# A change to a kernel

A Trainium2 kernel in raw Bass. Each change is traced through the code before it is run; then its result is given, and at the end why.

## The inputs

From the reference program:

~~~python
D_MODEL = 1024
BATCH = 1
SEQ = 256
DEPTH = 1
HEAD_DIM = 64
BRANCH_WIDTH = D_MODEL // 2
N_BRANCHES = 4
N_HEADS = BRANCH_WIDTH // HEAD_DIM
SSM_HEADS = N_HEADS
SSM_GROUPS = 2
SSM_STATE = 128
SSM_CONV = 4
SSM_CHUNK = 256
SSM_BC = SSM_GROUPS * SSM_STATE
SSM_CONV_DIM = BRANCH_WIDTH + 2 * SSM_BC
MOBA_BLOCK = 256
MOBA_TOPK = 3
MOBA_Q_CHUNK = 64
FOX_Q_BLOCK = 128
SWA_WINDOW = 128
SWA_KV_HEADS = 2
REL_BUCKETS = 32
REL_MAX_EXACT = REL_BUCKETS // 2
REL_MAX_DISTANCE = 1024
N_BIAS_HEADS = 2 * N_HEADS
D_FF = 256 * math.ceil(8 * D_MODEL / 3 / 256)
NORM_EPS = 1e-6
SPLIT_SIZES = (
    BRANCH_WIDTH,
    SSM_CONV_DIM,
    SSM_HEADS,
    3 * BRANCH_WIDTH,
    3 * BRANCH_WIDTH,
    N_HEADS,
    BRANCH_WIDTH,
    2 * SWA_KV_HEADS * HEAD_DIM,
    N_BRANCHES * D_MODEL,
)
D_IN_PROJ = sum(SPLIT_SIZES)
SPLIT_POINTS = [int(v) for v in np.cumsum(SPLIT_SIZES)[:-1]]
DEPTH_2 = 2
N_MIXERS = 2
HG_HEADS = 8
HG_DK = D_MODEL // HG_HEADS
HG_CHUNK = 64
def setup_inputs(seed=0):
    out = dict(first_inputs(seed))
    for name, value in second_inputs(seed + 1).items():
        if name != "x":
            out[name + "_2"] = value
    return out
def setup_inputs(seed=0):
    import zlib
    import numpy as np
    out = dict(_drawn_inputs(seed))
    spreads = {}
    factors = {'conv_b': 3.041,
     'sinks': 2.7,
     'norm_mix_2': 2.747,
     'norm_ffn_2': 3.103,
     'norm_final_2': 8.113,
     'hgrn_lb_2': 7.265,
     'hgrn_norm_2': 4.163,
     'lru_conv_b_2': 8.106,
     'lru_ba_2': 64.0,
     'lru_bx_2': 60.647}
    for name, (base, spread) in spreads.items():
        noise = np.random.default_rng([zlib.crc32(name.encode()), seed]).standard_normal(out[name].shape)
        drawn = base * np.exp(spread * noise) if base else spread * noise
        out[name] = jnp.asarray(drawn.astype(out[name].dtype))
    for name, factor in factors.items():
        out[name] = (out[name] * factor).astype(out[name].dtype)
    return out
~~~

## The kernel

This version passes the check below. Parts that the changes do not touch are left out, as marked.

~~~python
import math
from contextlib import ExitStack
import numpy as np
import concourse.bass as bass
from concourse import mybir
f32 = mybir.dt.float32
f32r = mybir.dt.float32r
i32 = mybir.dt.int32
ACT = mybir.ActivationFunctionType
ALU = mybir.AluOpType
D = 1024
FF = 2816
EPS = 1e-6
NEG = -1e30
LEVELS = [64, 32, 16, 8, 4, 2, 1]
NS = 3
UC = 2048
def shape_constants():
    idx = np.arange(384)
    dist = 255 - idx
    d = np.maximum(dist, 1).astype(np.float32)
    large = 16 + (np.log(d / np.float32(16)) / np.float32(math.log(64)) * np.float32(16)).astype(np.int32)
    large = np.minimum(large, 31)
    bucket = np.where(dist < 16, np.maximum(dist, 0), large)
    oh = np.zeros((34, 384), np.float32)
    oh[bucket, idx] = 1.0
    oh[:, dist < 0] = 0.0
    oh[32] = np.where(dist < 0, NEG, 0.0)
    oh[33] = np.where((dist < 0) | (dist >= 128), NEG, 0.0)
    hsel = np.zeros((2, 16), np.float32)
    hsel[0, :8] = 1.0
    hsel[1, 8:] = 1.0
    s = np.arange(128)[:, None]
    t = np.arange(128)[None, :]
    masks = [((s // (2 * m) == t // (2 * m)) & (s % (2 * m) < m) & (t % (2 * m) >= m)) for m in LEVELS]
    masks.append(s == t)
    lev = np.stack(masks, axis=1).astype(np.int32)
    return oh, hsel, np.ascontiguousarray(lev)
class Waits:
    def __init__(self, engine):
        self.engine = engine
        self.passed = {}
    def wait_ge(self, sem, value):
        if self.passed.get(sem.name, 0) < value:
            self.passed[sem.name] = value
            self.engine.wait_ge(sem, value)
class Own:
    def __init__(self, sem):
        self.sem = sem
        self.n = 0
    def mark(self, instruction):
        self.n += 1
        instruction.then_inc(self.sem, 1)
        return (self.sem, self.n)
def build(nc, a):
    V, A, G, T, S = nc.vector, nc.scalar, nc.gpsimd, nc.tensor, nc.sync
    vq, aq, gq, tq, sq = Waits(V), Waits(A), Waits(G), Waits(T), Waits(S)
    with ExitStack() as root:
        def sem(name):
            return root.enter_context(nc.semaphore(name))
        def sbuf(ctx, name, shape, dt=f32):
            return ctx.enter_context(nc.sbuf_tensor(name, shape, dt))
        raw = sbuf(root, "raw", [128, NS, UC])
        whi = sbuf(root, "whi", [128, NS, UC], f32r)
        wlo = sbuf(root, "wlo", [128, NS, UC], f32r)
        x = sbuf(root, "x_sb", [128, 2, D])
        hn = sbuf(root, "hn", [128, 2, D])
        shifted = ExitStack()
        eh = sbuf(shifted, "eh", [128, 8, 256], f32r)
        el = sbuf(shifted, "el", [128, 8, 256], f32r)
        shifted.close()
        sbuf(root, "gap_hh", [128, 24])
        hh = sbuf(root, "hh", [128, 8, 256], f32r)
        hl = sbuf(root, "hl", [128, 8, 256], f32r)
        wrow = sbuf(root, "wrow", [128, 2, D])
        ident = sbuf(root, "ident", [128, 128])
        vec = sbuf(root, "vec", [128, 128])
        st = sbuf(root, "st", [128, 24])
        diag = sbuf(root, "diag", [128, 2, 128])
        half = sbuf(root, "half", [128, 16])
        sbuf(root, "gap_stage", [128, 64])
        banks = [root.enter_context(nc.psum_tensor(f"bank{i}", [128, 512], f32)) for i in range(8)]
        mix = ExitStack()
        gate = sbuf(mix, "gate", [128, 2, 8, 256])
        sbuf(mix, "gap_bh", [128, 16])
        early = ExitStack()
        decs = sbuf(early, "decs", [128, 8, 384])
        early.close()
        bh = sbuf(mix, "bh", [128, 2, 4, 256], f32r)
        bl = sbuf(mix, "bl", [128, 2, 4, 256], f32r)
        area = sbuf(mix, "area", [128, 7200])
        qkv0 = sbuf(mix, "qkv0", [128, 3072])
        cb = sbuf(mix, "cb", [128, 2, 384])
        ring = sbuf(mix, "ring", [128, 3, 2, 384])
        tri = sbuf(mix, "tri", [128, 256])
        wfox = sbuf(mix, "wfox", [128, 3, 384])
        rates = sbuf(mix, "rates", [128, 2, 16])
        sums = sbuf(mix, "sums", [16, 256])
        dtf = sbuf(mix, "dtf", [128, 5, 2, 16])
        am = sbuf(mix, "am", [128, 2, 2, 8])
        sm = sbuf(mix, "sm", [128, 4, 2, 2])
        prow = sbuf(mix, "prow", [128, 40])
        dv = sbuf(mix, "dv", [128, 2, 128])
        mix.close()
        ffn = []
        for f in range(3):
            ctx = ExitStack()
            ffn.append((sbuf(ctx, f"gh_{f}", [128, 22, 256], f32r), sbuf(ctx, f"gl_{f}", [128, 22, 256], f32r),
                        sbuf(ctx, f"sg_{f}", [128, 2, 512]), sbuf(ctx, f"bc_f{f}", [128, 256])))
            ctx.close()
        hg = ExitStack()
        qT = sbuf(hg, "qT", [128, 8, 256])
        kT = sbuf(hg, "kT", [128, 8, 256])
        fT = sbuf(hg, "fT", [128, 8, 256])
        tot = sbuf(hg, "tot", [128, 4, 512])
        Ss = sbuf(hg, "Ss", [128, 16, 128])
        S01 = sbuf(hg, "S01", [128, 8, 128])
        vt = sbuf(hg, "vt", [128, 2, 1024])
        sgt = sbuf(hg, "sgt", [128, 2, 1024])
        og = sbuf(hg, "og", [128, 2, 1024])
        lev = sbuf(hg, "lev", [128, 8, 128], i32)
        nw = sbuf(hg, "nw", [128, 128])
        mstat = sbuf(hg, "mstat", [128, 16])
        bc_hg = sbuf(hg, "bc_hg", [128, 256])
        hg.close()
        lr = ExitStack()
        up = sbuf(lr, "up", [128, 8, 259])
        uc = sbuf(lr, "uc", [128, 8, 256])
        sbuf(lr, "gap_ch", [128, 104])
        ch = sbuf(lr, "ch", [128, 8, 256], f32r)
        cl = sbuf(lr, "cl", [128, 8, 256], f32r)
        rg = sbuf(lr, "rg", [128, 8, 256])
        ig = sbuf(lr, "ig", [128, 8, 256])
        aT = sbuf(lr, "aT", [128, 8, 256])
        th = sbuf(lr, "th", [128, 8, 256])
        yg = sbuf(lr, "yg", [128, 8, 256])
        bc_lr = sbuf(lr, "bc_lr", [128, 256])
        gw = sbuf(lr, "gw", [128, 2, 4, 512])
        lr.close()
        def two(ap):
            return ap.rearrange("p (k t) -> p k t", k=2)
        vrows = area[0:120, 6176:6304]
        rb = ring[0:34, 2, :, :].rearrange("p s n -> p (s n)")
        xbc = area[:, 0:8 * 259].rearrange("p (c n) -> p c n", n=259)
        xbs = area[:, 2080:2080 + 2048].rearrange("p (c n) -> p c n", n=256)
        xst = area[:, 4128:5152].rearrange("p (t n) -> p t n", n=512)
        xdt = area[:, 5152:6176].rearrange("p (t n) -> p t n", n=512)
        zs = area[:, 6176:7200].rearrange("p (t n) -> p t n", n=512)
        ym = area[:, 0:1024].rearrange("p (t n) -> p t n", n=512)
        wmoba = area[:, 3072:5120].rearrange("p (h n) -> p h n", n=256)
        wswa = area[:, 5120:7168].rearrange("p (h n) -> p h n", n=256)
        acc = hn[:, :, :].rearrange("p t n -> p (t n)").rearrange("p (c n) -> p c n", n=256)
        cst = hn[:, 0, 0:40].rearrange("p (i n) -> p i n", n=8)
        l0, l1, lam = vec[:, 104:112], vec[:, 112:120], vec[:, 96:104]
        bias16 = prow[:, 0:16].rearrange("p (o n) -> p o n", o=1).broadcast_to([128, 2, 16])
        dsk = prow[:, 24:32].rearrange("p (h o) -> p h o", o=1).broadcast_to([128, 8, 64])
        sinks = prow[:, 32:40]
        ae, nac = am[:, 0, 0, :], am[:, 1, :, :]
        aa = rates[:, :, 0:8]
        hn_flat = hn[:, :, :].rearrange("p t n -> p (t n)")
        dec_rows = [decs[:, 0:5, :], decs[:, 5:8, :]]
        fox_rows = [hn_flat[:, 0:1920].rearrange("p (h n) -> p h n", n=384), wfox[:, :, :]]
        def head_rows(rows, h):
            return rows[0][:, h, :] if h < 5 else rows[1][:, h - 5, :]
        lb, ilb = l0, l1
        def qkv(base):
            return (base[:, 0:1024].rearrange("p (c n) -> p c n", n=256),
                    base[:, 1024:2048].rearrange("p (c n) -> p c n", n=256),
                    base[:, 2048:3072].rearrange("p (t n) -> p t n", n=512))
        cq, ck, cv = qkv(qkv0)
        bq, bk, bv = qkv(area)
        dq, dk, _ = qkv(qkv0)
        units = []
        unit_at = {}
        def unit(key, pieces, kc, n):
            unit_at[key] = len(units)
            units.append((pieces, kc, n))
        def cols(key, w, n0, n, kc=8, k0=0):
            unit(key, [(0, n, w[k0 * 128:(k0 + kc) * 128, n0:n0 + n].rearrange("(c p) n -> p c n", p=128))], kc, n)
        w_in = a["w_in"][0]
        BRANCH = [0, 2, 1, 3]
        def two_k(key, w, n0):
            cols((*key, 0), w, n0, 512, 4, 0)
            cols((*key, 1), w, n0, 512, 4, 4)
        def gate_units(i, js=range(4)):
            for j in js:
                cols(("gate", i, j), w_in, 5392 + BRANCH[i] * 1024 + j * 256, 256)
        def branch_units(i):
            for j in range(2):
                cols(("br", i, j), a["w_branch"][0, BRANCH[i]], j * 512, 512, 4)
        def out_units(key, w):
            for j in range(4):
                cols((key, j), w, 0, 1024, 2, 2 * j)
        def ffn_units(f, wg, g0, wu, u0, wd):
            for j in range(11):
                cols(("g", f, j), wg, g0 + j * 256, 256)
                cols(("u", f, j), wu, u0 + j * 256, 256)
            for j in range(11):
                cols(("down", f, j), wd, 0, 1024, 2, 2 * j)
        for j in range(4):
            cols(("xbc", j), w_in, 512 + j * 256, 256)
        unit(("dtf",), [(0, 8, w_in[:, 1536:1544].rearrange("(c p) n -> p c n", p=128)),
                        (8, 8, w_in[:, 4616:4624].rearrange("(c p) n -> p c n", p=128)),
                        (16, 128, w_in[:, 5264:5392].rearrange("(c p) n -> p c n", p=128))], 8, 144)
        two_k(("z",), w_in, 0)
        for j in range(4):
            cols(("c", j), w_in, 3080 + j * 256, 256)
        two_k(("cv",), w_in, 3080 + 1024)
        gate_units(0)
        gate_units(1, (0, 1))
        for j in range(4):
            cols(("b", j), w_in, 1544 + j * 256, 256)
        two_k(("bv",), w_in, 1544 + 1024)
        gate_units(1, (2, 3))
        branch_units(0)
        for j in range(2):
            cols(("d", j), w_in, 4624 + j * 256, 256)
        cols(("dk",), w_in, 5136, 128)
        branch_units(1)
        gate_units(2)
        branch_units(2)
        gate_units(3)
        branch_units(3)
        out_units("wo", a["w_out"][0])
        ffn_units(0, a["w_ffn_gate"][0], 0, a["w_ffn_up"][0], 0, a["w_ffn_down"][0])
        hw = a["hgrn_w_in_2"][0]
        for j in range(4):
            cols(("hf", j), hw, 1024 + j * 256, 256)
            cols(("hq", j), hw, j * 256, 256)
        for j in range(2):
            two_k(("hv", j), hw, 2048 + j * 512)
            two_k(("hg", j), hw, 3072 + j * 512)
        out_units("ho", a["hgrn_w_out_2"][0])
        fi, fo = a["ffn_w_in_2"], a["ffn_w_out_2"]
        ffn_units(1, fi[0], 0, fi[0], FF, fo[0])
        lw = a["lru_w_in_2"][0]
        for j in range(4):
            cols(("lu", j), lw, 1024 + 256 * j, 256)
        cols(("ly", 0), lw, 0, 256)
        cols(("ly", 1), lw, 256, 256)
        cols(("ly", 2), lw, 512, 256)
        cols(("ly", 3), lw, 768, 256)
        out_units("lo", a["lru_w_out_2"][0])
        ffn_units(2, fi[1], 0, fi[1], FF, fo[1])
        NU = len(units)
        raw_value, loads = [], [0] * NS
        for j, (pieces, _, _) in enumerate(units):
            loads[j % NS] += 16 * len(pieces)
            raw_value.append(loads[j % NS])
        light = [(unit_at["g", f, 0] + 2, unit_at["g", f, 0] + 31) for f in range(3)]
        def on_pool(j, h):
            return h == 1 and any(u0 <= j < u1 for u0, u1 in light)
        def half_of(t, j, h):
            _, kc, n = units[j]
            return t[:, j % NS, :].rearrange("p (c n) -> p c n", c=kc)[:, kc // 2 * h:kc // 2 * h + kc // 2, 0:n]
        def whole(t, j):
            _, kc, n = units[j]
            return t[:, j % NS, :].rearrange("p (c n) -> p c n", c=kc)[:, :, 0:n]
        s_raw = [[sem(f"raw_landed{q}{h}") for h in range(2)] for q in range(NS)]
        s_hi = [[sem(f"whi_set{q}{h}") for h in range(2)] for q in range(NS)]
        s_lo = [[sem(f"wlo_set{q}{h}") for h in range(2)] for q in range(NS)]
        s_full = [sem(f"bank_full{b}") for b in range(8)]
        s_evac = [sem(f"bank_evacuated{b}") for b in range(8)]
        s_x = [sem("x_landed0"), sem("x_landed1")]
        s_row = [sem("row_even_landed"), sem("row_odd_landed"), sem("row_first_landed")]
        s_rowb, s_cols = sem("first_row_spread"), sem("columns_landed")
        s_small, s_u, s_w, s_hgw, s_out = (sem(n) for n in ("small_landed", "u_stored", "windows_landed", "hgrn_consts_landed", "out_stored"))
        s_const = sem("constants_set")
        s_hn, s_var, s_pow, s_diag = sem("hn_set"), sem("variance_set"), sem("rsqrt_set"), sem("factor_spread")
        s_hh, s_hlm = sem("hh_set"), sem("hl_mixed_set")
        s_conv0, s_conv, s_xbs = sem("conv_first_tap"), sem("conv_set"), sem("xbs_set")
        s_arg, s_exp, s_vec = sem("exp_argument_set"), sem("exp_set"), sem("vec_done")
        s_a = sem("decay_rate_set")
        s_xdt, s_dec, s_m = sem("xdt_set"), sem("mamba_decay_set"), sem("mamba_scores_set")
        s_sums, s_masked, s_copies = sem("sums_stored"), sem("sums_masked"), sem("u_copied")
        s_spread = [sem("decay_sums_spread"), sem("fox_sums_spread")]
        s_ymz, s_ysq, s_yn, s_bt = sem("ym_gated"), sem("ym_squared"), sem("ym_normed"), sem("bh_set")
        s_nm, s_pe, s_pn = sem("score_max_set"), sem("probabilities_set"), sem("probabilities_normed")
        s_acc, s_dk = sem("acc_added"), sem("keys_doubled")
        s_silu, s_gh, s_gl = sem("silu_set"), sem("gh_set"), sem("gl_set")
        s_dve, s_act, s_pool = sem("dve_own"), sem("act_own"), sem("pool_own")
# ... lines 282 to 292 left out
        def turn(key, b, fills=1):
            fills_of[b] += fills
            turns[key] = (b, evacuations[b], fills_of[b])
            evacuations[b] += 1
            return b
        def free(key):
            b, n, _ = turns[key]
            return s_evac[b], n
        def full(*key):
            b, _, n = turns[key]
            return s_full[b], n
        def evac(*key):
            b, n, _ = turns[key]
            return s_evac[b], n + 1
        def bank_of(*key):
            return banks[turns[key][0]]
        used = {}
        def row_ready(i):
            return (s_row[2], 16) if i == 0 else (s_row[i % 2], 16 * ((i + 1) // 2 if i % 2 else i // 2))
        rows = [a["norm_mix"][0], a["ssm_norm_w"][0], a["norm_ffn"][0], a["norm_final"], a["norm_mix_2"][0], a["norm_ffn_2"][0],
                a["norm_mix_2"][1], a["norm_ffn_2"][1], a["norm_final_2"]]
        def row_in(i):
            n = rows[i].shape[0]
            return wrow[:, i % 2, 0:n], rows[i].rearrange("(o n) -> o n", o=1).broadcast_to([128, n])
        def hh_set(e, k):
            return s_hh, 4 * e + (2 + k // 4 if e == 0 else k // 2) + 1
        def hl_set(e, k):
            if e == 1:
                return s_hlm, k // 2 + 1
            return evac("tr", e, 2 + k // 4) if e == 0 else evac("tr", e, k // 2)
        VAR = {k: i + 1 for i, k in enumerate(
            [("n", 0, 0), ("n", 0, 1), ("ssm", 0), ("ssm", 1), ("n", 2, 0), ("n", 2, 1), ("first", 0), ("first", 1), ("n", 3, 0), ("n", 3, 1)]
            + [("o", g2, tt) for g2 in range(2) for tt in range(2)] + [("n", e, t) for e in (5, 6, 7, 8) for t in range(2)])}
        HN = {e: 4 * i for i, e in enumerate((0, 2, 3, 5, 6, 7, 8))}
        def hn_set(e, i):
            return s_hn, HN[e] + i + 1
        CONST = {k: i + 1 for i, k in enumerate(["ident", "ones", "half", "pad", "tri"])}
        def const(name):
            return s_const, CONST[name]
        PAIRS = [(n, hp) for n in (1, 2, 3) for hp in range(4)]
        FILLS = [([("gate", 1, 0)], [("gate", 1, 1)]), ([("ym",), ("b", 0)], [("b", 1)]), ([("b", 2)], [("b", 3)]),
# ... lines 334 to 337 left out
        ATT = {1: (cq, ck, lambda h, t: cv[:, t, 64 * h:64 * h + 64], lambda h: h // 2, lambda h: head_rows(fox_rows, h), 1),
               2: (bq, bk, lambda h, t: bv[:, t, 64 * h:64 * h + 64], lambda h: h // 2, lambda h: wmoba[:, h, :], 0),
               3: (dq, dk, lambda h, t: dv[:, t, 64 * (h // 4):64 * (h // 4) + 64], lambda h: h // 4, lambda h: wswa[:, h, :], 1)}
        def at(n, h):
            return 8 * (n - 1) + h + 1
        TOT = {2: 0, 4: 256, 8: 384, 16: 448, 32: 480, 64: 496}
        def totals(j, m):
            return fT[:, 2 * j:2 * j + 2, :].rearrange("p k t -> p (k t)") if m == 1 else tot[:, j, TOT[m]:TOT[m] + 512 // m]
        def hi_set(j, h):
            return s_hi[j % NS][h], j // NS + 1
        def lo_set(j, h):
            return s_lo[j % NS][h], j // NS + 1
        COL = {0: 4, 2: 6, 3: 4, 5: 6, 6: 4, 7: 6, 8: 10}
        SPREAD = {e: 2 * i for i, e in enumerate((2, 3, 5, 6, 7))}
        ROW = {0: 0, 2: 2, 3: 4, 5: 5, 6: 6, 7: 7, 8: 8}
        def factor(e, t):
            return st[:, COL[e] + t:COL[e] + t + 1]
        at_level, level_no, LEVEL = [0] * 4, {}, {}
        def advance(key, pairs):
            for j in pairs:
                if at_level[j] < 9:
                    LEVEL.setdefault(key, []).append((j, at_level[j]))
                    level_no[j, at_level[j]] = len(level_no) + 1
                    at_level[j] += 1
# ... lines 362 to 372 left out
        def evacuated(*key):
            return s_evac[turns[key][0]]
        def halves_of(by_token):
            return [[(s, i) if by_token else (i, s) for i in range(2)] for s in range(2)]
        def tensor_program():
            rotation, rot_banks, side = [0], [[0, 1, 2]], [0]
            def next_bank():
                rotation[0] += 1
                return rot_banks[0][(rotation[0] - 1) % len(rot_banks[0])]
# ... lines 382 to 419 left out
            def of_norm(e):
                return (lambda k: hh_set(e, k)), (lambda k: hl_set(e, k))
            def project_columns(key, e, between=None):
                j = unit_at[key]
                b = turn(("col", *key), next_bank())
                tq.wait_ge(*free(("col", *key)))
                for m in range(units[j][2] // 128):
                    t = still(banks[b][:, 256 * m:256 * m + 256], j, m, hh, hl, range(8), *of_norm(e))
                    if between is not None and m == 0:
                        between()
                t.then_inc(s_full[b], 1)
                used[j, 0] = used[j, 1] = full("col", *key)
# ... lines 432 to 446 left out
            def transposes(c, e):
                for n in range(2):
                    b = turn(("tr", e, 2 * c + n), 4 + 2 * n + c)
                    for k in range(2):
                        for t in range(2):
                            col = 512 * c + 256 * n + 128 * k
                            tq.wait_ge(*hn_set(e, 2 * c + t))
                            tq.wait_ge(*free(("tr", e, 2 * c + n)))
                            tok = T.transpose(banks[b][:, 256 * k + 128 * t:256 * k + 128 * t + 128], hn[:, t, col:col + 128], ident[:, :])
                    tok.then_inc(s_full[b], 1)
            def spread_factors(e):
                turn(("fac", e), 4)
                tq.wait_ge(s_diag, SPREAD[e] + 2)
                tq.wait_ge(*free(("fac", e)))
                for t in range(2):
                    tok = T.matmul(banks[4][:, 128 * t:128 * t + 128], diag[:, t, :], ident[:, :], start=True, stop=True)
                tok.then_inc(s_full[4], 1)
# ... lines 464 to 546 left out
            def turn_columns():
                turn(("vec",), 6)
                tq.wait_ge(s_cols, 128)
                tq.wait_ge(*const("ident"))
                tq.wait_ge(*free(("vec",)))
                T.transpose(banks[6][:, 0:120], vrows, ident[0:120, 0:120]).then_inc(s_full[6], 1)
# ... lines 553 to 596 left out
            def mamba_out(h):
                c, mt = slice(64 * h, 64 * h + 64), head_rows(dec_rows, h)
                if h == 0:
                    turn(("y", 0), 6, 0)
                    turn(("y", 1), 7, 8)
                    tq.wait_ge(*free(("y", 0)))
                    tq.wait_ge(*free(("y", 1)))
                tq.wait_ge(s_xdt, 2)
                tq.wait_ge(s_m, h + 1)
                T.matmul(banks[6][:, c], mt[:, 0:128], xdt[:, 0, c], start=True, stop=True)
                T.matmul(banks[7][:, c], mt[:, 128:256], xdt[:, 0, c], start=True, stop=False)
                T.matmul(banks[7][:, c], mt[:, 256:384], xdt[:, 1, c], start=False, stop=True).then_inc(s_full[7], 1)
# ... lines 609 to 612 left out
            def branch(i, j):
                u = unit_at["br", i, j]
                for half_ in range(2):
                    b = turn(("br", i, j, half_), next_bank())
                    tq.wait_ge(*free(("br", i, j, half_)))
                    for m in range(2):
                        def ready(k):
                            return evac("ym", 1) if i == 0 else evac("o", i, 3)
                        tok = still(banks[b][:, 256 * m:256 * m + 256], u, 2 * half_ + m, bh[:, i % 2, :, :], bl[:, i % 2, :, :],
                                    range(4), ready, ready)
                    tok.then_inc(s_full[b], 1)
                used[u, 0] = used[u, 1] = full("br", i, j, 1)
# ... lines 625 to 662 left out
            def turned(n, hp):
                for h in (2 * hp, 2 * hp + 1):
                    b = turn(("pt", n, h), 3 if h % 2 else 6)
                    tq.wait_ge(s_pn, at(n, h))
                    tq.wait_ge(*free(("pt", n, h)))
                    for c in range(3):
                        tok = T.transpose(banks[b][:, 128 * c:128 * c + 128], ring[:, 1, h % 2, 128 * c:128 * c + 128], ident[:, :])
                    tok.then_inc(s_full[b], 1)
# ... lines 671 to 699 left out
            def feed_forward(f, e, e2):
                project_pair([("g", f, 0), ("u", f, 0)], e)
                for j in range(1, 11):
                    project_columns(("g", f, j), e)
                    project_columns(("u", f, j), e)
                gh, gl = ffn[f][0:2]
                add_product(("down", f), 11, gh, gl, lambda k: (s_gh, 11 * f + k // 2 + 1), lambda k: (s_gl, 11 * f + k // 2 + 1),
                            e2, e2 == 8)
# ... lines 708 to 727 left out
            def levels(*key):
                for j, i in LEVEL.get(key, []):
                    level(j, i)
# ... lines 731 to 748 left out
            def turn_outputs(cs):
                for c in cs:
                    b = turn(("tr", 4, c), 6 + c if c < 2 else c - 2)
                    tq.wait_ge(*free(("tr", 4, c)))
                    for t in range(2):
                        tq.wait_ge(*evac("oo", c // 2, t))
                        for k in range(2):
                            tok = T.transpose(banks[b][:, 256 * k + 128 * t:256 * k + 128 * t + 128],
                                              og[:, t, 256 * c + 128 * k:256 * c + 128 * k + 128], ident[:, :])
                    tok.then_inc(s_full[b], 1)
# ... lines 759 to 764 left out
            def behind(name, g2, part):
                levels(name, g2, part)
                if (name, g2, part) == ("hv", 1, 0):
                    outputs(0)
# ... lines 769 to 776 left out
            def lru_gates(h):
                tq.wait_ge(s_gw, 128)
                for i in range(2):
                    for n in (2 * h, 2 * h + 1):
                        b = turn(("lg", i, n), next_bank())
                        tq.wait_ge(s_conv, 8 + 2 * n + 2)
                        tq.wait_ge(*free(("lg", i, n)))
                        for dd in range(2):
                            c, out = slice(256 * i + 128 * dd, 256 * i + 128 * dd + 128), banks[b][:, 256 * dd:256 * dd + 256]
                            for k in (2 * n, 2 * n + 1):
                                tok = T.matmul(out, gw[:, h, k - 4 * h, c], uc[:, k, :], start=k == 2 * n, stop=k == 2 * n + 1)
                        tok.then_inc(s_full[b], 1)
# ... lines 789 to 803 left out
            def split(j, h):
                if j >= NU or (j, h) in done:
                    return
                done.add((j, h))
                aq.wait_ge(s_raw[j % NS][h], raw_value[j])
                if j >= NS:
                    aq.wait_ge(*used[j - NS, h])
                A.activation(half_of(whi, j, h), half_of(raw, j, h), ACT.Copy).then_inc(s_hi[j % NS][h], 1)
            def split_to(j):
                for i in range(j + 1):
                    split(i, 0)
                    split(i, 1)
            def use(key, ahead=NS - 1):
                split_to(unit_at[key] + ahead)
            def columns(key, dst, func, scale=1.0):
                use(key)
                b = bank_of("col", *key)
                aq.wait_ge(*full("col", *key))
                A.activation(dst, two(b[:, :]), func, scale=scale).then_inc(evacuated("col", *key), 1)
            def tokens(key, dst, func, scale=(1.0, 1.0)):
                use((*key, 0))
                use((*key, 1))
                for t in range(2):
                    aq.wait_ge(*full("tok", *key, t))
                    A.activation(dst[:, t, :], bank_of("tok", *key, t)[:, :], func, scale=scale[t]).then_inc(evacuated("tok", *key, t), 1)
            def square(e, t, c):
                aq.wait_ge(*free(("sq", e, t, c)))
                A.activation(bank_of("sq", e, t, c)[:, :], x[:, t, 512 * c:512 * c + 512], ACT.Square, scale=1.0 / 32,
                             accum_out=st[:, 2 * t + c:2 * t + c + 1]).then_inc(evacuated("sq", e, t, c), 1)
            def turned(c, e):
                for n in range(2):
                    q = 2 * c + n
                    aq.wait_ge(*full("tr", e, q))
                    A.activation(hh[:, 2 * q:2 * q + 2, :], two(bank_of("tr", e, q)[:, :]), ACT.Copy).then_inc(s_hh, 1)
            def project_pair(keys, e, bc, evacs):
                j = unit_at[keys[0]]
                turned(1, e)
                split(j + 1, 1)
                split_to(j + 2)
                aq.wait_ge(*full("fac", e))
                A.activation(bc[:, :], banks[4][:, 0:256], ACT.Copy).then_inc(evacuated("fac", e), 1)
                split(j + 3, 0)
                evacs[0]()
                split(j + 3, 1)
                evacs[1]()
# ... lines 849 to 883 left out
            def conv_first(dst, src, c, w0, b0, ready, first_set):
                aq.wait_ge(*ready)
                A.activation(dst, src[:, c, 0:256], ACT.Identity, scale=vec[:, w0 + c:w0 + c + 1],
                             bias=vec[:, b0 + c:b0 + c + 1]).then_inc(first_set, 1)
# ... lines 888 to 920 left out
            def gate_columns(i, j):
                if i >= 2 and j == 0:
                    aq.wait_ge(*(evac("br", 0, 1, 1) if i == 2 else (s_acc, 4)))
                columns(("gate", i, j), gate[:, i % 2, 2 * j:2 * j + 2, :], ACT.Tanh, 0.5)
# ... lines 925 to 935 left out
            def branch(i, j):
                use(("br", i, j))
# ... lines 938 to 963 left out
            def turned_out(i):
                n, hp = PAIRS[i]
                for h in (2 * hp, 2 * hp + 1):
                    aq.wait_ge(*full("pt", n, h))
                    aq.wait_ge(s_u, 16)
                    if i > 0:
                        aq.wait_ge(*full("o", *PAIRS[i - 1]))
                    A.activation(ring[:, 2, h % 2, :], bank_of("pt", n, h)[:, 0:384], ACT.Copy).then_inc(evacuated("pt", n, h), 1)
# ... lines 972 to 986 left out
            def values_out(i):
                n, hp = PAIRS[i]
                aq.wait_ge(*full("o", n, hp))
                if n > 1:
                    aq.wait_ge(*full("br", n - 2, 1, 1))
                A.activation(bh[:, ATT[n][5], hp, :], banks[7][:, 0:256], ACT.Copy).then_inc(s_bt, 1)
# ... lines 993 to 1013 left out
                def gate_of(j):
                    aq.wait_ge(*evac("col", "g", f, j))
                    A.activation(sg[:, j % 2, :], sg[:, j % 2, :], ACT.Silu).then_inc(s_silu, 1)
                def up_of(j):
                    aq.wait_ge(*evac("col", "u", f, j))
                    A.activation(gh[:, 2 * j:2 * j + 2, :], two(sg[:, j % 2, :]), ACT.Copy).then_inc(s_gh, 1)
# ... lines 1020 to 1033 left out
            def f_of(j):
                sl = slice(2 * j, 2 * j + 2)
                aq.wait_ge(*evac("col", "hf", j))
                A.activation(kT[:, sl, :], fT[:, sl, :], ACT.Sigmoid, scale=-1.0)
                A.activation(fT[:, sl, :], fT[:, sl, :], ACT.Sigmoid).then_inc(s_fsig, 1)
            def q_of(j):
                qj = qT[:, 2 * j:2 * j + 2, :]
                aq.wait_ge(*evac("col", "hq", j))
                A.activation(qj, qj, ACT.Silu).then_inc(s_q0, 1)
            def levels(*key):
                for j, i in LEVEL.get(key, []):
                    if i == 8:
                        aq.wait_ge(*full("lev", j, 8))
                        A.activation(S01[:, 2 * j:2 * j + 2, :], bank_of("lev", j, 8)[:, 0:256].rearrange("p (h t) -> p h t", h=2),
                                     ACT.Copy).then_inc(evacuated("lev", j, 8), 1)
# ... lines 1049 to 1063 left out
            def outputs(g2):
                for tt in range(2):
                    aq.wait_ge(*full("oo", g2, tt))
                    for i in range(4):
                        t = A.activation(hn[:, tt, 512 * g2 + 128 * i:512 * g2 + 128 * i + 128], bank_of("oo", g2, tt)[:, 128 * i:128 * i + 128],
                                         ACT.Square, accum_out=mstat[:, 8 * tt + 4 * g2 + i:8 * tt + 4 * g2 + i + 1])
                    t.then_inc(s_osq, 1)
            def turn_outputs(cs):
                for c in cs:
                    aq.wait_ge(*full("tr", 4, c))
                    aq.wait_ge(*used[unit_at["hg", 1, 1], 1])
                    A.activation(eh[:, 2 * c:2 * c + 2, :], two(bank_of("tr", 4, c)[:, :]), ACT.Copy).then_inc(s_hh, 1)
# ... lines 1076 to 1091 left out
            def conv_start(j):
                for c in (2 * j, 2 * j + 1):
                    conv_first(uc[:, c, :], up, c, 40, 72, evac("col", "lu", j), s_conv0)
            def lru_gates(h):
                for i, (dst, b0) in enumerate(((ig, 88), (rg, 80))):
                    for n in (2 * h, 2 * h + 1):
                        aq.wait_ge(*full("lg", i, n))
                        for dd in range(2):
                            c = 2 * n + dd
                            t = A.activation(dst[:, c, :], bank_of("lg", i, n)[:, 256 * dd:256 * dd + 256], ACT.Sigmoid,
                                             bias=vec[:, b0 + c:b0 + c + 1])
                        t.then_inc(evacuated("lg", i, n), 1)
            def tangents(h):
                for c in range(4 * h, 4 * h + 4):
                    aq.wait_ge(*evac("lg", 1, c // 2))
                    A.activation(th[:, c, :], rg[:, c, :], ACT.Tanh, scale=vec[:, 120 + c:121 + c])
            def decays(h):
                for c in range(4 * h, 4 * h + 4):
                    A.activation(aT[:, c, :], rg[:, c, :], ACT.Exp, scale=vec[:, 96 + c:97 + c]).then_inc(s_aa, 1)
            def root_of(n):
                sl = slice(2 * n, 2 * n + 2)
                aq.wait_ge(s_tr, n + 1)
                A.activation(rg[:, sl, :], rg[:, sl, :], ACT.Sqrt).then_inc(s_root, 1)
            def gelu(n):
                sl = slice(2 * n, 2 * n + 2)
                aq.wait_ge(*evac("col", "ly", n))
                A.activation(yg[:, sl, :], yg[:, sl, :], ACT.Gelu_apprx_tanh).then_inc(s_gel, 1)
            def gated(n):
                sl = slice(2 * n, 2 * n + 2)
                aq.wait_ge(s_gy, n + 1)
                A.activation(ch[:, sl, :], yg[:, sl, :], ACT.Copy).then_inc(s_uch, 1)
# ... lines 1123 to 1155 left out
            def split(j, h):
                if j >= NU or (j, h) in done:
                    return
                done.add((j, h))
                if on_pool(j, h):
                    return
                vq.wait_ge(*hi_set(j, h))
                V.tensor_tensor(half_of(wlo, j, h), half_of(raw, j, h), half_of(whi, j, h).bitcast(f32), ALU.subtract).then_inc(s_lo[j % NS][h], 1)
            def split_to(j):
                for i in range(j + 1):
                    split(i, 0)
                    split(i, 1)
            def use(key, ahead=NS - 1):
                split_to(unit_at[key] + ahead)
            def by_row(e, t, c, row):
                h = slice(512 * c, 512 * c + 512)
                V.tensor_tensor(hn[:, t, h], x[:, t, h], wrow[:, row % 2, h], ALU.mult).then_inc(s_hn, 1)
            def mean_of(name, e, t, c):
                col = 2 * t
                vq.wait_ge(*evac("sq", e, t, c))
                V.tensor_scalar(name, st[:, col:col + 1], st[:, col + 1:col + 2], EPS, ALU.add, ALU.add).then_inc(s_var, 1)
            def turned(c, e):
                for n in range(2):
                    q = 2 * c + n
                    sl = slice(2 * q, 2 * q + 2)
                    vq.wait_ge(*hh_set(e, 2 * q))
                    V.tensor_tensor(hl[:, sl, :], two(bank_of("tr", e, q)[:, :]), hh[:, sl, :].bitcast(f32),
                                    ALU.subtract).then_inc(evacuated("tr", e, q), 1)
            def spread_factor(e):
                for t in range(2):
                    vq.wait_ge(s_pow, VAR["n", e, t])
                    V.tensor_copy(diag[:, t, :], factor(e, t).broadcast_to([128, 128])).then_inc(s_diag, 1)
            def project_pair(keys, e, evacs):
                j = unit_at[keys[0]]
                turned(1, e)
                split(j + 1, 1)
                spread_factor(e)
                split_to(j + 2)
                split(j + 3, 0)
                evacs[0]()
                split(j + 3, 1)
                evacs[1]()
            def scaled(dst, key, e, bc):
                vq.wait_ge(*full("col", *key))
                vq.wait_ge(*evac("fac", e))
                V.tensor_tensor(dst, two(bank_of("col", *key)[:, :]), bc[:, :].rearrange("p (o t) -> p o t", o=1).broadcast_to([128, 2, 256]),
                                ALU.mult).then_inc(evacuated("col", *key), 1)
# ... lines 1203 to 1256 left out
            def normed(t, c):
                h = slice(512 * c, 512 * c + 512)
                vq.wait_ge(s_x[t], 16)
                vq.wait_ge(s_rowb, c + 1)
                vq.wait_ge(s_pow, VAR["n", 0, t])
                V.scalar_tensor_tensor(hn[:, t, h], x[:, t, h], factor(0, t), banks[2 + c][:, :], ALU.mult, ALU.mult).then_inc(s_hn, 1)
            def square(t):
                vq.wait_ge(s_x[t], 16)
                half_ = x[:, t, 512:1024]
                squared[t] = own.mark(V.tensor_tensor_reduce(out=hn[:, t, 512:1024], in0=half_, in1=half_, op0=ALU.mult, op1=ALU.add,
                                                             scale=1.0, scalar=0.0, accum_out=st[:, 2 * t + 1:2 * t + 2]))
            def mean(t):
                vq.wait_ge(*squared[t])
                m = own.mark(V.tensor_scalar(st[:, 2 * t + 1:2 * t + 2], st[:, 2 * t + 1:2 * t + 2], 1.0 / 1024, EPS, ALU.mult, ALU.add))
                vq.wait_ge(*evac("sq", 0, t, 0))
                vq.wait_ge(*m)
                V.tensor_scalar(factor(0, t), st[:, 2 * t:2 * t + 1], st[:, 2 * t + 1:2 * t + 2], None, ALU.add).then_inc(s_var, 1)
# ... lines 1274 to 1290 left out
            def conv_taps(dst, src, c, w0, n):
                vq.wait_ge(s_conv0, n)
                for k in (1, 2):
                    m = own.mark(V.scalar_tensor_tensor(dst, src[:, c, k:k + 256], vec[:, w0 + 8 * k + c:w0 + 8 * k + c + 1], dst, ALU.mult, ALU.add))
                    vq.wait_ge(*m)
                V.scalar_tensor_tensor(dst, src[:, c, 3:259], vec[:, w0 + 24 + c:w0 + 25 + c], dst, ALU.mult, ALU.add).then_inc(s_conv, 1)
# ... lines 1297 to 1309 left out
            def softplus_begin(y, tmp):
                V.scalar_tensor_tensor(tmp[0], y, -1.0, y, ALU.mult, ALU.min).then_inc(s_arg, 1)
            def softplus_ratio(tmp):
                e, z, q, p = tmp
                vq.wait_ge(*own.mark(V.tensor_scalar(z, e, 2.0, None, ALU.add)))
                vq.wait_ge(*own.mark(V.reciprocal(z, z)))
                vq.wait_ge(*own.mark(V.tensor_tensor(z, z, e, ALU.mult)))
                vq.wait_ge(*own.mark(V.tensor_tensor(q, z, z, ALU.mult)))
                return own.mark(V.tensor_scalar(p, q, 1.0 / 17.0, None, ALU.mult))
            def softplus_series(tmp, ks, before):
                e, z, q, p = tmp
                vq.wait_ge(*before)
                for k in ks:
                    before = own.mark(V.scalar_tensor_tensor(p, p, 1.0 / k, q, ALU.add, ALU.mult))
                    vq.wait_ge(*before)
                return before
            def softplus_end(y, tmp, before):
                e, z, q, p = tmp
                vq.wait_ge(*before)
                vq.wait_ge(*own.mark(V.scalar_tensor_tensor(p, p, 1.0, z, ALU.add, ALU.mult)))
                vq.wait_ge(*own.mark(V.tensor_scalar(e, y, 0.0, None, ALU.max)))
                return own.mark(V.scalar_tensor_tensor(e, p, 2.0, e, ALU.mult, ALU.add))
# ... lines 1332 to 1434 left out
            def normalise(i):
                n, hp = PAIRS[i]
                for h in (2 * hp, 2 * hp + 1):
                    s = h % 2
                    pr, su, rc = ring[:, 1, s, :], sm[:, 2, s, :], sm[:, 3, s, :]
                    vq.wait_ge(s_pe, at(n, h))
                    if n == 3:
                        vq.wait_ge(*own.mark(V.tensor_tensor(su, su, rc, ALU.add)))
                    vq.wait_ge(*own.mark(V.reciprocal(rc, su)))
                    V.tensor_scalar(pr[:, 0:128], pr[:, 0:128], rc[:, 0:1], None, ALU.mult)
                    V.tensor_scalar(pr[:, 128:384], pr[:, 128:384], rc[:, 1:2], None, ALU.mult).then_inc(s_pn, 1)
            def values_rest(i):
                n, hp = PAIRS[i]
                slot = ATT[n][5]
                vq.wait_ge(s_bt, 2 + 4 * (n - 1) + hp + 1)
                V.tensor_tensor(bl[:, slot, hp, :], banks[7][:, 0:256], bh[:, slot, hp, :].bitcast(f32),
                                ALU.subtract).then_inc(evacuated("o", n, hp), 1)
# ... lines 1452 to 1495 left out
                def gate_of(j):
                    if j >= 2:
                        vq.wait_ge(s_gl, 11 * f + j - 1)
                    scaled(two(sg[:, j % 2, :]), ("g", f, j), e, bc)
                def up_of(j):
                    s = sg[:, j % 2, :]
                    vq.wait_ge(s_silu, 11 * f + j + 1)
                    vq.wait_ge(*full("col", "u", f, j))
                    V.tensor_tensor(s, s, bank_of("col", "u", f, j)[:, :], ALU.mult).then_inc(evacuated("col", "u", f, j), 1)
                    vq.wait_ge(s_gh, 11 * f + j + 1)
                    V.tensor_tensor(gl[:, 2 * j:2 * j + 2, :], two(s), gh[:, 2 * j:2 * j + 2, :].bitcast(f32), ALU.subtract).then_inc(s_gl, 1)
# ... lines 1507 to 1521 left out
            def f_of(j):
                sl = slice(2 * j, 2 * j + 2)
                scaled(fT[:, sl, :], ("hf", j), 3, bc_hg)
                vq.wait_ge(s_fsig, j + 1)
                for c in (2 * j, 2 * j + 1):
                    t = V.tensor_scalar(fT[:, c, :], fT[:, c, :], ilb[:, c:c + 1], lb[:, c:c + 1], ALU.mult, ALU.add)
                    if c == 2 * j + 1:
                        t.then_inc(s_f, 1)
                    t = V.tensor_scalar(kT[:, c, :], kT[:, c, :], ilb[:, c:c + 1], None, ALU.mult)
                t.then_inc(s_k, 1)
            def q_of(j):
                scaled(qT[:, 2 * j:2 * j + 2, :], ("hq", j), 3, bc_hg)
# ... lines 1534 to 1556 left out
            def levels(*key):
                for j, i in LEVEL.get(key, []):
                    level(j, i)
            def outputs(g2):
                for tt in range(2):
                    b = bank_of("oo", g2, tt)
                    mcol = mstat[:, 8 * tt + 4 * g2:8 * tt + 4 * g2 + 4]
                    vq.wait_ge(s_osq, 2 * g2 + tt + 1)
                    V.tensor_scalar(mcol, mcol, 1.0 / 128, EPS, ALU.mult, ALU.add).then_inc(s_var, 1)
                    vq.wait_ge(s_pow, VAR["o", g2, tt])
                    vq.wait_ge(s_g, 2 * g2 + 2)
                    for i in range(4):
                        c = slice(128 * (4 * g2 + i), 128 * (4 * g2 + i) + 128)
                        t = V.scalar_tensor_tensor(og[:, tt, c], b[:, 128 * i:128 * i + 128], mcol[:, i:i + 1], sgt[:, tt, c], ALU.mult, ALU.mult)
                    t.then_inc(evacuated("oo", g2, tt), 1)
            def turn_outputs(cs):
                for c in cs:
                    sl = slice(2 * c, 2 * c + 2)
                    vq.wait_ge(*hh_set(4, 2 * c))
                    V.tensor_tensor(el[:, sl, :], two(bank_of("tr", 4, c)[:, :]), eh[:, sl, :].bitcast(f32),
                                    ALU.subtract).then_inc(evacuated("tr", 4, c), 1)
# ... lines 1578 to 1601 left out
            def u_of(j):
                vq.wait_ge(s_pad, 1)
                scaled(up[:, 2 * j:2 * j + 2, 3:259], ("lu", j), 6, bc_lr)
            def y_of(j):
                scaled(yg[:, 2 * j:2 * j + 2, :], ("ly", j), 6, bc_lr)
            def conv_unit(j):
                for c in (2 * j, 2 * j + 1):
                    conv_taps(uc[:, c, :], up, c, 40, 8 + c + 1)
            def gated_input(n):
                sl = slice(2 * n, 2 * n + 2)
                vq.wait_ge(*evac("lg", 0, n))
                V.tensor_tensor(ig[:, sl, :], ig[:, sl, :], uc[:, sl, :], ALU.mult).then_inc(s_ti, 1)
            def input_factor(n):
                sl = slice(2 * n, 2 * n + 2)
                vq.wait_ge(s_aa, 2 * n + 2)
                vq.wait_ge(*own.mark(V.tensor_tensor(rg[:, sl, :], aT[:, sl, :], aT[:, sl, :], ALU.mult)))
                V.scalar_tensor_tensor(rg[:, sl, :], rg[:, sl, :], 1.0, th[:, sl, :], ALU.add, ALU.mult).then_inc(s_tr, 1)
            def scan(n):
                sl = slice(2 * n, 2 * n + 2)
                vq.wait_ge(s_root, n + 1)
                vq.wait_ge(s_ti, n + 1)
                vq.wait_ge(*own.mark(V.tensor_tensor(rg[:, sl, :], rg[:, sl, :], ig[:, sl, :], ALU.mult)))
                for c in (2 * n, 2 * n + 1):
                    t = V.tensor_tensor_scan(ig[:, c, :], aT[:, c, :], rg[:, c, :], 0.0, ALU.mult, ALU.add)
                t.then_inc(s_scan, 1)
            def gated(n):
                sl = slice(2 * n, 2 * n + 2)
                vq.wait_ge(s_gel, n + 1)
                vq.wait_ge(s_scan, n + 1)
                V.tensor_tensor(yg[:, sl, :], yg[:, sl, :], ig[:, sl, :], ALU.mult).then_inc(s_gy, 1)
            def gated_rest(n):
                sl = slice(2 * n, 2 * n + 2)
                vq.wait_ge(s_uch, n + 1)
                V.tensor_tensor(cl[:, sl, :], yg[:, sl, :], ch[:, sl, :].bitcast(f32), ALU.subtract).then_inc(s_hs, 1)
# ... lines 1636 to 1674 left out
        def gpsimd_program():
            done = set()
            def split_to(j):
                for i in range(j + 1):
                    split(i)
            def split(j):
                if j >= NU or j in done:
                    return
                done.add(j)
                if on_pool(j, 1):
                    gq.wait_ge(*hi_set(j, 1))
                    G.tensor_tensor(half_of(wlo, j, 1), half_of(raw, j, 1), half_of(whi, j, 1).bitcast(f32), ALU.subtract).then_inc(s_lo[j % NS][1], 1)
            def use(key, ahead=NS - 1):
                split_to(unit_at[key] + ahead)
            def power(col, name, n=1):
                gq.wait_ge(s_var, VAR[name])
                return G.tensor_tensor(col, col, half[:, 0:n], ALU.pow)
            def load_row(i):
                out, src = row_in(i)
                G.dma_start(out, src).then_inc(s_row[i % 2], 16)
            def diagonal(t, base, step):
                gq.wait_ge(*own_p.mark(G.memset(t[:, :], 0.0)))
                return G.affine_select(out=t[:, :], in_=t[:, :], compare_op=ALU.not_equal, fill=1.0, base=base,
                                       pattern=[[step, 128]], channel_multiplier=1)
            def triangle(t, fill, step=1):
                return G.affine_select(out=t, in_=t, compare_op=ALU.is_ge, fill=fill, base=0, pattern=[[step, 128]], channel_multiplier=-step)
            diagonal(ident, 0, -1).then_inc(s_const, 1)
            G.memset(vec[0:1, :], 1.0).then_inc(s_const, 1)
            G.memset(half[:, :], -0.5).then_inc(s_const, 1)
            G.memset(xbc[:, :, 0:3], 0.0).then_inc(s_const, 1)
            gq.wait_ge(*const("half"))
            for t in range(2):
                power(factor(0, t), ("n", 0, t)).then_inc(s_pow, 1)
# ... lines 1708 to 1791 left out
            def feed_forward(f, e2, twice=False):
                for j in range(11):
                    use(("g", f, j))
                    use(("u", f, j))
                add_product(("down", f), 11, e2, twice)
            feed_forward(0, 3, True)
            def products(j):
                gq.wait_ge(s_f, j + 1)
                for m in (2, 4, 8, 16, 32, 64):
                    pair = totals(j, m // 2).rearrange("p (n o) -> p n o", o=2)
                    t = G.tensor_tensor(totals(j, m).rearrange("p (n o) -> p n o", o=1), pair[:, :, 0:1], pair[:, :, 1:2], ALU.mult)
                    if m < 64:
                        gq.wait_ge(*own_p.mark(t))
                t.then_inc(s_tot, 1)
            def scaled_gate(g2):
                sl = slice(512 * g2, 512 * g2 + 512)
                for t in range(2):
                    if g2 == t == 1:
                        gq.wait_ge(s_q, max(lev_q.values()))
                    gq.wait_ge(*evac("tok", "hg", g2, t))
                    gq.wait_ge(s_hgw, 32)
                    G.tensor_tensor(sgt[:, t, sl].rearrange("p (h v) -> p h v", v=128), sgt[:, t, sl].rearrange("p (h v) -> p h v", v=128),
                                    nw[:, :].rearrange("p (o v) -> p o v", o=1).broadcast_to([128, 4, 128]), ALU.mult).then_inc(s_g, 1)
# ... lines 1815 to 1850 left out
            def load(j, h):
                pieces, kc, _ = units[j]
                dst = half_of(raw, j, h)
                if j >= NS:
                    sq.wait_ge(*lo_set(j - NS, h))
                for c0, w, src in pieces:
                    S.dma_start(dst[:, :, c0:c0 + w], src[:, kc // 2 * h:kc // 2 * h + kc // 2, :]).then_inc(s_raw[j % NS][h], 16)
# ... lines 1858 to 1889 left out
_INS = ['x', 'w_in', 'conv_w', 'conv_b', 'dt_bias', 'a_log', 'd_skip', 'ssm_norm_w', 'forget_bias', 'sinks', 'rel_bias',
# ... lines 1891 to 1894 left out
def kernel(**inputs):
# ... lines 1896 to 1902 left out
    for name, v in given.items():
        arrays[f"in_{name}"] = v
        args[name] = nc.dram_tensor(f"in_{name}", v.shape, mybir.dt.from_np(v.dtype), kind="ExternalInput").ap()
    args["u_scratch"] = nc.dram_tensor("u_scratch", (16, 384), f32, kind="Internal").ap()
    args["u_copies"] = nc.dram_tensor("u_copies", (16, 128, 384), f32, kind="Internal").ap()
    args["sums_scratch"] = nc.dram_tensor("sums_scratch", (16, 256), f32, kind="Internal").ap()
    args["out"] = nc.dram_tensor("out_0", (1, 256, 1024), f32, kind="ExternalOutput").ap()
# ... lines 1910 to 1913 left out
~~~

## The check

Each version is built for the chip and then run in the instruction-level simulator with its race detector on. The run must end, and the outputs must be finite and agree with the reference within bounds. A version can fail by a data race, a semaphore race, a deadlock, NaN or inf, wrong values, a read of memory that it has not written, or a refusal by the build. The simulator fills memory that was never written with NaN and refuses most reads of bytes that still belong to an earlier tile.

## Change 1, to the kernel above

~~~diff
--- before.py
+++ after.py
@@ -64,21 +64,25 @@
         whi = sbuf(root, "whi", [128, NS, UC], f32r)
         wlo = sbuf(root, "wlo", [128, NS, UC], f32r)
         x = sbuf(root, "x_sb", [128, 2, D])
+        sbuf(root, "gap_hn", [128, 16])
         hn = sbuf(root, "hn", [128, 2, D])
         shifted = ExitStack()
+        sbuf(shifted, "gap_eh", [128, 16])
         eh = sbuf(shifted, "eh", [128, 8, 256], f32r)
         el = sbuf(shifted, "el", [128, 8, 256], f32r)
         shifted.close()
-        sbuf(root, "gap_hh", [128, 24])
+        sbuf(root, "gap_hh", [128, 32])
         hh = sbuf(root, "hh", [128, 8, 256], f32r)
         hl = sbuf(root, "hl", [128, 8, 256], f32r)
+        sbuf(root, "gap_wrow", [128, 16])
         wrow = sbuf(root, "wrow", [128, 2, D])
+        half = sbuf(root, "half", [128, 16])
         ident = sbuf(root, "ident", [128, 128])
         vec = sbuf(root, "vec", [128, 128])
         st = sbuf(root, "st", [128, 24])
+        sbuf(root, "gap_diag", [128, 8])
         diag = sbuf(root, "diag", [128, 2, 128])
-        half = sbuf(root, "half", [128, 16])
-        sbuf(root, "gap_stage", [128, 64])
+        sbuf(root, "gap_stage", [128, 16])
         banks = [root.enter_context(nc.psum_tensor(f"bank{i}", [128, 512], f32)) for i in range(8)]
         mix = ExitStack()
         gate = sbuf(mix, "gate", [128, 2, 8, 256])
~~~

### Trace

1. The hunk, in diff order.
   - `gap_hn` [128,16] adds 64 B per partition before `hn`.
   - `gap_eh` adds 64 B inside `shifted`, before `eh` and `el`.
   - `gap_hh` grows from 96 B to 128 B, before `hh` and `hl`.
   - `gap_wrow` adds 64 B before `wrow`.
   - `half` moves from after `diag` to before `ident`, at the same shape.
   - `gap_diag` adds 32 B before `diag`.
   - `gap_stage` shrinks from 256 B to 64 B.
   - No semaphore, bank, instruction, shape of a used tensor or index changes.

2. Root addresses before, per partition, from the start of the declared tensors. `raw`, `whi` and `wlo` take 3*24576 = 73728. `x` ends at 81920 and `hn` at 90112. `hh` starts at 90208 and `hl` ends at 106592. `wrow` ends at 114784, `ident` at 115296, `vec` at 115808, `st` at 115904, `diag` at 116928, `half` at 116992, and `gap_stage` at 117248.

3. Root addresses after. `x` ends at 81920, `hn` spans 81984 to 90176, `hh` starts at 90304, and `hl` ends at 106688. `wrow` spans 106752 to 114944, `half` ends at 115008, `ident` at 115520, `vec` at 116032, and `st` at 116128. `diag` spans 116160 to 117184 and `gap_stage` ends at 117248. The end is the same byte, so `mix`, `ffn`, `hg` and `lr` keep their bases.

4. Does the space still fit? The largest region is `mix`: 16384 + 64 + 16384 + 28800 + 12288 + 3072 + 9216 + 1024 + 4608 + 128 + 1024 + 640 + 128 + 64 + 160 + 1024 = 95008. With the root this is 212256. The Trainium skill's SBUF page leaves about 208 KiB = 212992 after the descriptor scratch. The margin is a few hundred bytes, and it is the same on both sides because the root end is unchanged. `lr` needs 8288+8192+416+16384+40960+1024+16384 = 91648, which is less.

5. Alignment. Every inserted size is 64, 128, 64, 64, 32 or 64 B, so every start listed in step 3 is a multiple of 32. The Trainium skill's SBUF page asks for a start at a multiple of the element size; 4 bytes is satisfied, for f32r too.

6. Can `eh`/`el` now reach a different live buffer? They were at 90112 to 106496 and are now at 90240 to 106624. The new top lies below the end of `hl`, 106688, and below `wrow` at 106752. The new bottom lies above the end of `hn`, 90176. Their bytes therefore meet only `gap_hh`, `hh` and `hl`, as before.

7. Does the changed relative shift create a new overlapping pair? Before, `hh` sat 96 B above `eh`; now it sits 64 B above (90304 - 90240). One k row is 1024 B.
   - First: `hh` row 0 is 90304 to 91328. It meets `eh` row 0 (90240 to 91264) and 64 B of `eh` row 1.
   - Middle: `hh` row 4 meets `eh` rows 4 and 5.
   - Last: `hh` row 7 ends at 98496 and meets 64 B of `el` row 0, which starts at 98432.
   - `hl` row 7 meets `el` row 7 only.
   
   With 96 B the pairs were identical, only with 96 B of spill. No row pair appears that was absent.

8. Is the write of `eh` in `turn_outputs` ordered after reads of `hh`? `turn_outputs` waits `aq.wait_ge(*used[unit_at["hg", 1, 1], 1])` before writing `eh[:, 2*c:2*c+2, :]`, and those units are the last users of `hh` and `hl` for norm 3. `el` is written after `hh_set(4, 2 * c)`, which follows that ACT write. In `turn_outputs` this closes the first direction for 64 B as for 96 B.

9. The other direction is the norm-2 and norm-5 `turned` writes to `hh` over `eh` rows still read by the "wo" and "ho" products. The `add_product` lines are left out. The printed `transposes` wait on `hn_set(e, ...)`, and `by_row` takes `hn` from `x`; the unseen lines decide the rest. The geometry of step 7 gives them no pair they did not already order, so nothing new arises from the move.

10. `half` is moved: who writes it? `G.memset(half[:, :], -0.5).then_inc(s_const, 1)` runs, then `gq.wait_ge(*const("half"))` precedes `power`. `CONST` numbers follow the memset order, which is untouched. The name `half` is bound before this use, and nothing between its old and new place uses it.

11. Do any views depend on neighbours? `hn_flat[:, 0:1920]` stays within 2048 elements, `vec[:, 120 + c:121 + c]` reaches 128 at c = 7, and `cst` ends at 40. `diag[:, t, :]` and `st` slices stay inside. No printed access runs past a tensor into a moved neighbour. The gaps are never read.

12. Weighing: the change is a relayout with equal total. The riskiest access is the `eh` write over `hh` rows, closed in `turn_outputs` by the `used[unit_at["hg", 1, 1], 1]` wait, and by the unchanged overlap pairs. The forecast is that the version passes.

Verdict before the run: it passes the check (chance of passing: 96 in 100).

### Result

The version passed the check. It also gave the right result on a Trainium2 chip.

## Why change 1 passed

A near version read memory that it had not written, or went out of bounds:

~~~text
RuntimeError: Attempt to read data for sbuf tensor eh (id: 13) accessed memory that's potentially conflicting with
  - hl (line 62, 
~~~

From that version to this one:

~~~diff
--- before.py
+++ after.py
@@ -72,9 +72,10 @@
         el = sbuf(shifted, "el", [128, 8, 256], f32r)
         shifted.close()
+        sbuf(root, "gap_hh", [128, 32])
         hh = sbuf(root, "hh", [128, 8, 256], f32r)
         hl = sbuf(root, "hl", [128, 8, 256], f32r)
         sbuf(root, "gap_wrow", [128, 16])
         wrow = sbuf(root, "wrow", [128, 2, D])
-        sbuf(root, "gap_ident", [128, 16])
+        half = sbuf(root, "half", [128, 16])
         ident = sbuf(root, "ident", [128, 128])
         vec = sbuf(root, "vec", [128, 128])
@@ -82,6 +83,5 @@
         sbuf(root, "gap_diag", [128, 8])
         diag = sbuf(root, "diag", [128, 2, 128])
-        half = sbuf(root, "half", [128, 16])
-        sbuf(root, "gap_stage", [128, 32])
+        sbuf(root, "gap_stage", [128, 16])
         banks = [root.enter_context(nc.psum_tensor(f"bank{i}", [128, 512], f32)) for i in range(8)]
         mix = ExitStack()
~~~

The easiest break is the partial overlap of `eh`/`el` with `hh`/`hl`. What keeps it right is `sbuf(root, "gap_hh", [128, 32])`: `eh` spans 90240 to 98432 and `hh` starts at 90304, so `hl` starts at 98496, 64 B beyond the end of `eh`. `hh` lies above `eh`, as it did by 96 B before, and `hl` never meets `eh`.

The near version lacks that line. Its hunk position indicates that `gap_eh` was there. `hh` then starts at 90176 and `hl` at 98368, so row 0 of `hl` covers the last 64 B of row 7 of `eh`. The message names exactly `eh` being read against `hl`.

Likely course: `out_units` cuts the product by k, two rows per unit, so rows 6 and 7 of `eh` are read last. Norm 2's `turned` can already be writing row 0 of `hl` while the "wo" product reads them. The order in `add_product` is not printed. In the passing layout the first `hh` rows meet only `eh` rows 0 to 4, and the first `hl` rows meet `el` rows 0 to 4.

The rule comes from the message and the check: bytes shared by two tensors may not be taken while the other is still to be read.

The trace in hindsight. The forecast was right. Step 7 decided it: it recounts correctly, with 64 B of spill in place of 96 B and the same row pairs. The addresses in steps 2 and 3, the 95008 B of `mix` and the total of 212256 B all recount.

Step 12 names the write of `eh` over `hh` as the riskiest access. The near version more likely failed in the direction of step 9, `hl` written before `eh` was fully read; there the unchanged pairs of step 7 are what closes it. Steps 8 and 9 rest on left-out lines: those that set `used` for the "hg" units, and `add_product`. The result settles both directions for this layout, in the simulator and on the chip.

To carry over. When gaps move tensors that share bytes in part, compute the overlapping row pairs and the sign of the offset: 64 B above leaves the pairs of the passing layout, while 64 B below adds row 0 of `hl` over row 7 of `eh`.
